# A change to a kernel

A Trainium2 kernel in raw Bass. Each change is traced through the code before it is run; then its result is given, and at the end why.

## The inputs

From the reference program:

~~~python
D_MODEL = 1024
BATCH = 1
SEQ = 512
DEPTH = 1
DEC_BATCH = 8
DEC_SEQ = 4
PAST_LEN = 1024
PAGE_SIZE = 128
D_CONV = D_MODEL // 2
CONV_W = 31
N_HEADS = 16
HEAD_DIM = D_MODEL // N_HEADS
N_KV_HEADS = 4
KV_GROUP = N_HEADS // N_KV_HEADS
IDX_HEADS = 8
IDX_DIM = 64
TOPK_MAX = 256
Q_BLOCK = 128
ROPE_THETA = 500000.0
ROPE_FRAC = 4
PEER_HEADS = 8
PEER_NKEYS = 128
PEER_N_EXPERTS = PEER_NKEYS * PEER_NKEYS
PEER_DQ = 128
PEER_TOPK = 16
PEER_BLOCK = 128
ALPHA = (2.0 * DEPTH) ** 0.25
BETA = (8.0 * DEPTH) ** -0.25
LN_EPS = 1e-5
kernel_name = 'gated_conformer_dsa_peer_decoder_step'
_gather_rows = jax.vmap(lambda a, i: jnp.take(a, i, axis=0))
_drawn_inputs = setup_inputs
def setup_inputs(seed: int = 0) -> dict:
    key = jax.random.key(seed)
    ks = jax.random.split(key, 24)
    n_pages = PAST_LEN // PAGE_SIZE
    n_used = DEC_BATCH * n_pages
    n_pool = n_used + max(1, n_used // 4)
    nrm = lambda k, shape: jax.random.normal(k, shape, dtype=jnp.float32)
    sizes, _ = _proj_layout()
    col_scale = jnp.concatenate([jnp.full((s,), sc, dtype=jnp.float32) for s, sc in
                                 zip(sizes, (1.0, 1.0, 1.0, BETA, 1.0, 1.0, 1.0, 1.0, 1.0))])
    page_table = jax.random.permutation(ks[0], n_pool)[:n_used].reshape(DEC_BATCH, n_pages).astype(jnp.int32)
    return {
        'x_prompt': nrm(ks[1], (BATCH, SEQ, D_MODEL)),
        'x_sample': nrm(ks[2], (DEC_BATCH, DEC_SEQ, D_MODEL)),
        'cache_k': nrm(ks[3], (n_pool, PAGE_SIZE, N_KV_HEADS, HEAD_DIM)),
        'cache_v': nrm(ks[4], (n_pool, PAGE_SIZE, N_KV_HEADS, HEAD_DIM)) * BETA,
        'cache_kidx': nrm(ks[5], (n_pool, PAGE_SIZE, IDX_DIM)),
        'state_conv': nrm(ks[6], (DEC_BATCH, CONV_W - 1, D_CONV)) * 0.5,
        'page_table': page_table,
        'w_in': nrm(ks[7], (D_MODEL, sum(sizes))) * D_MODEL ** -0.5 * col_scale,
        'conv_w': nrm(ks[8], (CONV_W, D_CONV)) * CONV_W ** -0.5,
        'conv_b': nrm(ks[9], (D_CONV,)) * 0.01,
        'conv_ln_g': 1.0 + 0.05 * nrm(ks[10], (D_CONV,)),
        'conv_ln_b': 0.01 * nrm(ks[11], (D_CONV,)),
        'w_conv_out': nrm(ks[12], (D_CONV, D_MODEL)) * D_CONV ** -0.5 * BETA,
        'w_out': nrm(ks[13], (D_MODEL, D_MODEL)) * D_MODEL ** -0.5 * BETA,
        'ln1_g': 1.0 + 0.05 * nrm(ks[14], (D_MODEL,)),
        'ln1_b': 0.01 * nrm(ks[15], (D_MODEL,)),
        'peer_w_query': nrm(ks[16], (D_MODEL, PEER_HEADS, PEER_DQ)) * D_MODEL ** -0.5,
        'peer_keys1': nrm(ks[17], (PEER_HEADS, PEER_NKEYS, PEER_DQ // 2)) * (PEER_DQ // 2) ** -0.5,
        'peer_keys2': nrm(ks[18], (PEER_HEADS, PEER_NKEYS, PEER_DQ // 2)) * (PEER_DQ // 2) ** -0.5,
        'peer_u': nrm(ks[19], (PEER_N_EXPERTS, D_MODEL)) * D_MODEL ** -0.5,
        'peer_v': nrm(ks[20], (PEER_N_EXPERTS, D_MODEL)) * BETA,
        'ln2_g': 1.0 + 0.05 * nrm(ks[21], (D_MODEL,)),
        'ln2_b': 0.01 * nrm(ks[22], (D_MODEL,)),
    }
def setup_inputs(seed=0):
    import zlib
    import numpy as np
    out = dict(_drawn_inputs(seed))
    spreads = {}
    factors = {'conv_b': 4.539, 'conv_ln_b': 6.29, 'ln2_b': 5.67}
    for name, (base, spread) in spreads.items():
        noise = np.random.default_rng([zlib.crc32(name.encode()), seed]).standard_normal(out[name].shape)
        drawn = base * np.exp(spread * noise) if base else spread * noise
        out[name] = __import__('jax').numpy.asarray(drawn.astype(out[name].dtype))
    for name, factor in factors.items():
        out[name] = (out[name] * factor).astype(out[name].dtype)
    return out
~~~

## The kernel

This version passes the check below. Parts that the changes do not touch are left out, as marked.

~~~python
from contextlib import ExitStack
import numpy as np
import concourse.bass as bass
from concourse import mybir
F32 = mybir.dt.float32
U32 = mybir.dt.uint32
I32 = mybir.dt.int32
ALU = mybir.AluOpType
ACT = mybir.ActivationFunctionType
AX = mybir.AxisListType
P = 128
D_MODEL = 1024
SEQ = 512
N_TILES = SEQ // P
DEC_BATCH, DEC_SEQ = 8, 4
N_SAMPLE = DEC_BATCH * DEC_SEQ
N_TOKENS = SEQ + N_SAMPLE
PAST_LEN, PAGE = 1024, 128
N_PAGES = PAST_LEN // PAGE
N_POOL = 80
D_CONV, CONV_W = 512, 31
N_HEADS, HEAD_DIM, N_KV = 16, 64, 4
# ... lines 23 to 25 left out
ROPE_THETA, ROPE_DIM = 500000.0, 16
# ... lines 27 to 29 left out
PEER_HEADS, PEER_NKEYS, PEER_DQ, PEER_TOPK = 8, 128, 128, 16
SLOTS = PEER_HEADS * PEER_TOPK
# ... lines 32 to 35 left out
KC = D_MODEL // P
# ... lines 37 to 49 left out
Z_COLS = Z_GA + D_MODEL
N_ROT = (Z_V - Z_Q) // HEAD_DIM
HEAD_AT = [(2 * (i // 8) + i % 2) * KV_GROUP + i // 2 % KV_GROUP for i in range(N_HEADS)]
BLK = 512
N_BLK = Z_COLS // BLK
BLK_REST = Z_COLS - N_BLK * BLK
RING = 4
CONV_PARAMS = CONV_W + 3
QB = 2 * DEC_SEQ
# ... lines 59 to 61 left out
def _build(nc, io, ctx):
# ... lines 63 to 77 left out
    def sb(name, cols, parts=P, dt=F32):
        return ctx.enter_context(nc.sbuf_tensor(name, [parts, cols], dt))
# ... lines 80 to 86 left out
    zt = sb("zt", Z_COLS)
    small = sb("small", 944)
    z_stage_b = sb("z_stage_b", BLK)
# ... lines 90 to 94 left out
    qT = queries[:, 0:2048]
    qiT = queries[:, 2048:3072]
    soft_score = sb("soft_score", 5 * SEQ)
    soft = soft_score[:, 0:2048]
    score = soft_score[:, 2048:2560]
    bias = sb("bias", SEQ)
# ... lines 101 to 104 left out
    uah = sb("uah", U_COLS + 2 * D_MODEL)
    uT = uah[:, 0:U_COLS]
    actT = uah[:, U_COLS:U_COLS + D_MODEL]
    h_t = uah[:, U_COLS + D_MODEL:]
    eidx = sb("eidx", SLOTS, dt=U32)
    gate = sb("gate", SLOTS)
    late = sb("late", 2 * D_MODEL + RING * P + 6 * SLOTS)
    y_v = late[:, 0:1024]
    h_u = late[:, 1024:2048]
    diag = late[:, 2048:2560]
    gelu_a = late[:, 2560:2688]
    dots = late[:, 2688:2816]
    w_v = late[:, 2816:2944]
    e_v = late[:, 2944:3072].bitcast(U32)
    e_u = late[:, 3072:3200].bitcast(U32)
    g_u = late[:, 3200:3328]
    rings = sb("rings", 2 * RING * D_MODEL)
    rope_tmp = soft[:, 0:2 * N_ROT * ROPE_DIM]
    bank = [ctx.enter_context(nc.psum_tensor(f"bank{i}", [P, BLK], F32)) for i in range(4)]
    acc = ctx.enter_context(nc.psum_tensor("acc", [P, D_MODEL], F32))
    wide = ctx.enter_context(nc.psum_tensor("wide", [P, D_MODEL], F32))
    s_bank = bank[0:2]
    t_bank = bank[2:4]
    zs = nc.dram_tensor("z_rows", (N_TILES + 1, P, Z_COLS), F32, kind="Internal").ap()
    att_s = nc.dram_tensor("att_sample", (DEC_BATCH, P, HEAD_DIM), F32, kind="Internal").ap()
# ... lines 130 to 140 stand in the diff
    pk = peer_keys[:, :].rearrange("p (h n) -> p h n", h=PEER_HEADS)
    cp = conv_p[:, :].rearrange("p (c n) -> p c n", c=CC)
    kT3 = kT[0:HEAD_DIM, :].rearrange("p (h n) -> p h n", h=N_KV)
    v3 = vrows[:, :].rearrange("p (t n) -> p t n", t=N_TILES)
    qT3 = qT[0:HEAD_DIM, :].rearrange("p (h n) -> p h n", h=N_HEADS)
    qiT3 = qiT[0:IDX_DIM, :].rearrange("p (h n) -> p h n", h=IDX_HEADS)
    sc2 = soft[:, 0:2 * SEQ].rearrange("p (b n) -> p b n", b=2)
    pt2 = soft[:, 2 * SEQ:4 * SEQ].rearrange("p (b n) -> p b n", b=2)
# ... lines 149 to 152 left out
    aT3 = actT[:, :].rearrange("p (c n) -> p c n", c=KC)
    u_ring = rings[:, 0:RING * D_MODEL].rearrange("p (r n) -> p r n", r=RING)
    v_ring = rings[:, RING * D_MODEL:].rearrange("p (r n) -> p r n", r=RING)
    dg = diag[:, :].rearrange("p (r n) -> p r n", r=RING)
    sk = zt[:, 0:2048].rearrange("p (h s n) -> p h s n", h=PEER_HEADS, s=2)
    cand = zt[:, 2048:4096].rearrange("p (h n) -> p h n", h=PEER_HEADS)
    onehot = qT[:, :].rearrange("p (x n) -> p x n", n=PEER_TOPK)
# ... lines 160 to 184 left out
    g_max = small[:, 96:104]
    g_sum = small[:, 104:112]
    g_inv = small[:, 112:120]
    logits = small[:, 256:384]
    key_bank = [*t_bank, *s_bank]
# ... lines 190 to 204 stand in the diff
    roped = sem("roped")
    rows_out = sem("rows_out")
    v_kept = sem("v_kept")
    transposed = sem("transposed")
    t_copied = sem("t_copied")
# ... lines 210 to 250 left out
    u_in = [sem(f"u_in{k}") for k in range(RING)]
    v_in = [sem(f"v_in{k}") for k in range(RING)]
# ... lines 253 to 289 left out
    smp_k = zt[:, 0:2 * K_COLS].rearrange("p (j n) -> p j n", j=2)
# ... lines 291 to 293 left out
    smp_e = vrows[0:N_SAMPLE, :].rearrange("p (b n) -> p b n", b=DEC_BATCH)
    smp_p = soft_score[:, 0:K_COLS]
    smp_ki = [soft_score[0:IDX_DIM, K_COLS:2 * K_COLS], zt[0:IDX_DIM, 2 * K_COLS:3 * K_COLS]]
    smp_wb = [soft_score[0:N_SAMPLE, 2056 + 32 * i:2088 + 32 * i] for i in range(2)]
# ... lines 298 to 300 left out
    smp_eb = soft_score[0:N_SAMPLE, 2312:2440]
    smp_o = soft_score[:, 2440:2504]
    smp_score = uah[0:N_SAMPLE, 0:K_COLS]
    smp_relu = uah[0:N_SAMPLE, K_COLS:2 * K_COLS]
# ... lines 305 to 309 left out
    smp_choose = queries[0:N_SAMPLE, 2816:3072]
    smp_sel = smp_choose.rearrange("p (b n) -> p b n", b=DEC_BATCH)
    smp_causal = small[0:N_SAMPLE, 168:168 + DEC_SEQ]
    smp_wi = small[0:N_SAMPLE, 160:168]
    smp_stat = small[:, 176:190]
    smp_acc3 = conv_acc[:, 0:CC * N_SAMPLE].rearrange("p (c b n) -> p c b n", c=CC, b=DEC_BATCH)
    smp_acc = conv_acc[:, 0:CC * N_SAMPLE].rearrange("p (c n) -> p c n", c=CC)
    page_s = small[0:1, 192:192 + DEC_BATCH * N_PAGES].bitcast(I32)
    def wait_apart(eng, semaphore, value):
        eng.wait_ge(semaphore, value)
        eng.sem_inc(passed, 1)
    S_T = N_TILES
    block = ctx.enter_context(nc.Block())
# ... lines 323 to 329 stand in the diff
    AT_S_SUM, AT_S_TOPK, AT_S_ATT, AT_S_TAIL = 0.04, 0.28, 0.66, 1.36
    S_IDX_STEP = (AT_S_TOPK - AT_S_SUM) / DEC_BATCH
    S_ATT_STEP = (AT_S_TAIL - AT_S_ATT) / DEC_BATCH
    def tail_at(x, n):
        return x if n == P else AT_S_TAIL + (x - AT_TAIL) * (2.0 - AT_S_TAIL) / (1.0 - AT_TAIL)
    class Strand:
        def __init__(self, pieces):
            self.pieces = pieces
            self.at = next(pieces, None)
        def step(self):
            self.at = next(self.pieces, None)
    def weave(front, slots, upto=None):
        while slots.at is not None or (front.at is not None and (upto is None or front.at < upto)):
            if slots.at is None or (front.at is not None and front.at < slots.at and (upto is None or front.at < upto)):
                front.step()
            else:
                slots.step()
    def nothing():
        return Strand(iter(()))
    @block.sync
    def _(sp):
# ... lines 351 to 365 stand in the diff
            sp.dma_start(rope[0:n, :], io["rope"][t, 0:n, :]).then_inc(z_loaded, 16)
        def norm_loads(t, n, x_rows):
            sp.wait_ge(hu_ready, t + 1)
            sp.dma_start(h_t[0:n, :], x_rows).then_inc(x_in, 16)
            sp.dma_start(ln_gb[0:n], io["ln1"].partition_broadcast(n)).then_inc(x_in, 16)
        def front(t):
            tile_loads(t, P)
            sp.dma_start(causal[:, :], io["causal"][t]).then_inc(z_loaded, 16)
            sp.wait_ge(u_ready, t + 1)
            sp.dma_start(io["conv_prompt"], zt[P - (CONV_W - 1):P, Z_A:Z_A + D_CONV]).then_inc(rows_out, 16)
            sp.wait_ge(roped, t + 1)
            sp.dma_start(io["k_prompt"][t], zt[:, Z_K:Z_K + D_KV]).then_inc(rows_out, 16)
            sp.dma_start(io["v_prompt"][t], zt[:, Z_V:Z_V + D_KV]).then_inc(rows_out, 16)
            sp.dma_start(io["kidx_prompt"][t], zt[:, Z_KI:Z_KI + IDX_DIM]).then_inc(rows_out, 16)
            sp.wait_ge(pv_mm, t * N_HEADS + N_HEADS)
            norm_loads(t, P, io["x_rows"][t])
# ... lines 382 to 386 left out
        def front_sample():
            n = N_SAMPLE
            yield 0.0
            tile_loads(S_T, n)
# ... lines 391 to 395 left out
            for h in range(IDX_HEADS):
                sp.dma_start(smp_wi[h * DEC_SEQ:(h + 1) * DEC_SEQ, :],
                             zs[S_T, 0:n, Z_WI + h].rearrange("(b q) -> q b", q=DEC_SEQ),
                             allow_slow_non_contiguous=True).then_inc(page_in, 16)
            sp.wait_ge(page_in, 16 * 12)
            sp.wait_ge(u_ready, S_T + 1)
            sp.dma_start(io["conv_sample"][:, CONV_W - 1 - DEC_SEQ:, :],
                         zt[0:n, Z_A:Z_A + D_CONV]).then_inc(rows_out, 16)
            sp.dma_start(io["conv_sample"][:, 0:CONV_W - 1 - DEC_SEQ, :],
                         io["state_conv"][:, DEC_SEQ:, :]).then_inc(rows_out, 16)
            sp.wait_ge(roped, S_T + 1)
            sp.dma_start(io["k_sample"], zt[0:n, Z_K:Z_K + D_KV]).then_inc(rows_out, 16)
            sp.dma_start(io["v_sample"], zt[0:n, Z_V:Z_V + D_KV]).then_inc(rows_out, 16)
            sp.dma_start(io["kidx_sample"], zt[0:n, Z_KI:Z_KI + IDX_DIM]).then_inc(rows_out, 16)
            sp.wait_ge(rows_out, 64 * N_TILES + 80)
            sp.wait_ge(t_copied, N_TILES * GROUPS + 5)
            def page(b, j):
                at = b * N_PAGES + j
                return sp.value_load(page_s[0:1, at:at + 1], min_val=0, max_val=N_POOL - 1)
# ... lines 415 to 421 left out
            for b in range(DEC_BATCH):
# ... lines 423 to 434 left out
                sp.dma_start(smp_v[0:DEC_SEQ, N_PAGES, :],
                             zs[S_T, b * DEC_SEQ:(b + 1) * DEC_SEQ, Z_V:Z_V + D_KV]).then_inc(kv_in, 16)
# ... lines 437 to 441 left out
            sp.dma_start(att_s[DEC_BATCH - 1], smp_o).then_inc(s_rows, 16)
            sp.wait_ge(s_rows, 16 * DEC_BATCH + 16)
            for b in range(DEC_BATCH):
                rows = att_s[b].rearrange("(h q) d -> q h d", q=QB)[0:DEC_SEQ]
                dst = zt[b * DEC_SEQ:(b + 1) * DEC_SEQ, Z_Q:Z_Q + D_MODEL].rearrange("q (h d) -> q h d", h=N_HEADS)
# ... lines 447 to 454 stand in the diff
        sample = Strand(front_sample())
        weave(sample, nothing(), 1.0)
        finish(N_TILES - 2, P, (N_TILES - 1) * SLOTS + RING, io["y_prompt"][N_TILES - 2])
        weave(sample, nothing())
        finish(N_TILES - 1, P, N_TILES * SLOTS + RING, io["y_prompt"][N_TILES - 1])
        n = N_SAMPLE
        sp.wait_ge(routed, S_T + 2)
# ... lines 462 to 467 left out
        for k in range(4):
            rows, cols = slice(n * k, n * (k + 1)), slice(Q_SLOTS * k, Q_SLOTS * (k + 1))
            sp.dma_start(e_u[rows, 0:Q_SLOTS], e_s[:, cols]).then_inc(scratch_in, 16)
            sp.dma_start(g_u[rows, 0:Q_SLOTS], g_s[:, cols]).then_inc(scratch_in, 16)
            sp.dma_start(h_u[rows, :], h_s).then_inc(scratch_in, 16)
        finish(S_T, n, N_TILES * SLOTS + Q_SLOTS + RING, io["y_sample"])
        sp.wait_ge(y_stored, 16 * (N_TILES + 2))
        sp.wait_ge(rows_out, 64 * N_TILES + 80)
    @block.gpsimd
    def _(pool):
        for dst in (uT, kT, kiT, vrows):
            nc.gpsimd.memset(dst, 0.0).then_inc(s_zero, 1)
# ... lines 480 to 485 stand in the diff
        pool.dma_start(iota16, io["iota16"]).then_inc(consts_in, 16)
        pool.dma_start(quarter, io["quarter"]).then_inc(consts_in, 16)
        pool.wait_ge(s_zero, 5)
        def keep_values(t):
            pool.wait_ge(z_loaded, 48 * t + 48)
            nc.gpsimd.tensor_copy(v3[:, t, :], zt[:, Z_V:Z_V + D_KV]).then_inc(v_kept, 1)
        def hand_over(u, v):
            if v is not None:
                pool.wait_ge(dotted, v * SLOTS + SLOTS + RING)
                wait_apart(pool, summed, v * SLOTS + RING)
# ... lines 496 to 504 left out
        def fetch(ring, place, table, numbers, s, done):
            offs = bass.IndirectOffsetOnAxis(ap=numbers[:, s:s + 1], axis=0)
            nc.gpsimd.indirect_dma_start(ring[:, place, :], None, table, offs).then_inc(done[place], 16)
        def fetch_u(u, s):
            wait_apart(pool, dotted, u * SLOTS + s + 1)
            fetch(u_ring, s % RING, io["peer_u"], e_u, s, u_in)
        def fetch_v(v, s):
# ... lines 512 to 514 left out
            fetch(v_ring, s % RING, io["peer_v"], e_v, s, v_in)
        def fetches(u, v, n):
            for s in range(n + LAG):
                if u is not None and s < n:
                    fetch_u(u, s)
# ... lines 520 to 535 stand in the diff
        with pool.Fori(1, N_TILES - 1) as t:
            hand_over(t, t - 1)
            for s in range(N_STEPS):
                if s < SLOTS:
                    fetch_u(t, s)
# ... lines 541 to 545 left out
        for s in range(N_STEPS):
# ... lines 547 to 550 left out
            if s == 2:
                pool.wait_ge(routed, S_T + 1)
# ... lines 553 to 558 left out
        for s in range(Q_SLOTS):
            fetch_u(S_T, s)
        pool.wait_ge(dotted, S_T * SLOTS + Q_SLOTS + RING)
        pool.wait_ge(summed, S_T * SLOTS + RING)
        nc.gpsimd.tensor_copy(e_v, e_u).then_inc(ev_ready, 1)
        pool.wait_ge(ev_ready, S_T + 1)
        for s in range(Q_SLOTS):
            fetch_v(S_T, s)
# ... lines 567 to 601 stand in the diff
            nc.scalar.activation(zt[0:n, Z_GC:], zt[0:n, Z_GC:], ACT.Sigmoid).then_inc(gates_ready, 1)
        def copy_group(g, dst, src):
            act.wait_ge(transposed, g + 1)
            nc.scalar.copy(dst, src).then_inc(t_copied, 1)
        def deviation(number, n):
            act.wait_ge(var_ready, number + 1)
            nc.scalar.activation(rstd[0:n, :], mean_var[0:n, 1:2], ACT.Sqrt).then_inc(std_ready, 1)
        def tail(t, n):
# ... lines 610 to 619 left out
            for r in range(2):
                yield tail_at(0.552 + 0.003 * r, n)
                act.wait_ge(m_trans, 2 * t + r + 1)
                nc.scalar.copy(aT3[:, 4 * r:4 * r + 4, 0:n], quarters(t_bank[r])).then_inc(m_copied, 1)
# ... lines 624 to 626 left out
            for r in range(2):
                yield tail_at(0.642 + 0.003 * r, n)
                act.wait_ge(h_trans, 2 * t + r + 1)
                nc.scalar.copy(aT3[:, 4 * r:4 * r + 4, 0:n], quarters(t_bank[r])).then_inc(h_copied, 1)
            for r in range(2):
                yield tail_at(0.675 + 0.023 * r, n)
                act.wait_ge(pq_mm, 2 * t + r + 1)
                nc.scalar.copy(qhT[:, 4 * r:4 * r + 4, 0:n], quarters(s_bank[r])).then_inc(pq_copied, 1)
# ... lines 635 to 645 left out
        def front(t):
            yield 0.0
            gates(t, P)
            here = bass.ds(t * P, P)
            t_view = [b[:, :].rearrange("p (c n) -> p c n", c=4) for b in t_bank]
            yield 0.025
            copy_group(t * GROUPS, kT3[:, :, here], t_view[0][0:HEAD_DIM])
            copy_group(t * GROUPS + 1, kiT[0:IDX_DIM, here], t_bank[1][0:IDX_DIM, 0:P])
            for g in range(2):
                yield 0.03
                copy_group(t * GROUPS + 2 + g, qiT3[:, 4 * g:4 * g + 4, :], t_view[g % 2][0:IDX_DIM])
            for g in range(4):
                yield 0.035 + 0.002 * g
                copy_group(t * GROUPS + 4 + g, qT3[:, 4 * g:4 * g + 4, :], t_view[g % 2][0:HEAD_DIM])
            chain.link(nc.scalar.copy(uT3[:, :, 0:CONV_W - 1], uT3[:, :, P:P + CONV_W - 1]))
            chain.restart()
            copy_group(t * GROUPS + 8, uT3[:, :, CONV_W - 1:], t_view[0])
            for h in range(IDX_HEADS):
                yield AT_IDX + 0.005 * h + 0.001
                act.wait_ge(idx_mm, t * IDX_HEADS + h + 1)
                if h >= 2:
                    act.wait_ge(idx_used, t * IDX_HEADS + h - 1)
                nc.scalar.activation(sc2[:, h % 2, :], s_bank[h % 2][:, :], ACT.Relu).then_inc(idx_relu, 1)
            def exp(h):
                act.wait_ge(maxed, t * N_HEADS + h + 1)
                nc.scalar.activation(sc2[:, h % 2, :], sc2[:, h % 2, :], ACT.Exp, bias=neg_max[:, h:h + 1],
                                     scale=ATT_SCALE, accum_out=row_sum[:, HEAD_AT[h]:HEAD_AT[h] + 1]).then_inc(exped, 1)
            yield AT_ATT
            exp(0)
            for h in range(N_HEADS):
                if h + 1 < N_HEADS:
                    yield AT_ATT + (h + 1) * HEAD_STEP
                    exp(h + 1)
                yield AT_ATT + (h + 1.05) * HEAD_STEP
                act.wait_ge(p_trans, t * N_HEADS + h + 1)
                if h >= 2:
                    act.wait_ge(pv_mm, t * N_HEADS + h - 1)
                nc.scalar.copy(pt2[:, h % 2, :], t_bank[h % 2][:, :]).then_inc(p_copied, 1)
            yield from tail(t, P)
        def front_sample():
# ... lines 686 to 704 left out
            act.sem_inc(s_idx_mm, 2)
            act.sem_inc(s_idx_sum, 2)
            act.sem_inc(s_pv, 1)
            act.sem_inc(s_idx_relu, 1)
            act.sem_inc(s_o, 1)
            act.sem_inc(s_rows, 16)
            qi_all = smp_qiT.rearrange("p (h n) -> p h n", h=IDX_HEADS)
            for b in range(DEC_BATCH):
# ... lines 713 to 716 left out
                nc.scalar.copy(smp_qi[b % 2], qi_all[:, :, new]).then_inc(s_new, 1)
# ... lines 718 to 724 left out
            for b in range(DEC_BATCH):
                new = slice(b * DEC_SEQ, (b + 1) * DEC_SEQ)
                at = AT_S_ATT + b * S_ATT_STEP
                yield at
                act.wait_ge(s_pv, b + 1)
                for half in range(2):
                    rows = slice(HEAD_DIM * half, HEAD_DIM * (half + 1))
                    nc.scalar.copy(smp_qbd[rows, :, 32 * half:32 * half + 32].rearrange("p j (h q) -> p j h q", q=QB),
                                   smp_qall[rows, :, :, b * DEC_SEQ:b * DEC_SEQ + QB])
                nc.scalar.copy(smp_eb, smp_e[:, b, :])
                nc.scalar.copy(smp_k[:, :, PAST_LEN:], smp_knew[:, :, new]).then_inc(s_qbd, 1)
                yield at + 0.45 * S_ATT_STEP
                act.wait_ge(s_max, b + 1)
                pieces = ((s_bank[0][:, :], 0), (s_bank[1][:, :], BLK), (t_bank[0][:, 0:DEC_SEQ], 2 * BLK))
                for j, (src, col) in enumerate(pieces):
                    last = nc.scalar.activation(smp_p[:, col:col + src.shape[1]], src, ACT.Exp, bias=smp_stat[:, 4:5],
                                                scale=ATT_SCALE, accum_out=smp_stat[:, 5 + j:6 + j])
                last.then_inc(s_exp, 1)
                for j, (src, lo, hi) in enumerate(((t_bank[1], 0, 4), (wide[:, 0:BLK], 4, 8))):
                    yield at + (0.6 + 0.05 * j) * S_ATT_STEP
                    act.wait_ge(s_pt, b * 3 + j + 1)
                    nc.scalar.copy(smp_pt[:, lo:hi, :], src[:, :].rearrange("p (t n) -> p t n", t=4)).then_inc(s_ptc, 1)
                act.wait_ge(s_pt, b * 3 + 3)
                nc.scalar.copy(smp_pt[0:DEC_SEQ, 8, :], wide[0:DEC_SEQ, BLK:BLK + P]).then_inc(s_ptc, 1)
            yield from tail(S_T, n)
        def hand_over(u, v, n=SLOTS, total=None):
            if v is not None:
                act.wait_ge(dotted, v * SLOTS + SLOTS + RING if total is None else total)
                nc.scalar.activation(gelu_a[:, 0:n], dots[:, 0:n], ACT.Gelu).then_inc(gelued, 1)
            if u is not None:
# ... lines 755 to 757 left out
                nc.scalar.copy(h_u, h_t).then_inc(hu_ready, 1)
            if v is not None:
                act.wait_ge(weighted, v + 1)
        def diagonals(v, n, lag, m, weights_id):
            for s in range(n):
                yield (s + lag - 1) / N_STEPS
                act.wait_ge(summed, v * SLOTS + s + 1)
                nc.scalar.activation(dg[:, s % RING, 0:m], weights_id, ACT.Copy,
                                     scale=w_v[:, s:s + 1]).then_inc(diag_ready, 1)
        def finish(v, n):
            act.wait_ge(var2_ready, v + 1)
# ... lines 769 to 777 stand in the diff
            finish(t - 1, P)
        hand_over(N_TILES - 1, N_TILES - 2)
        sample = Strand(front_sample())
        weave(sample, Strand(diagonals(N_TILES - 2, SLOTS, LAG, P, ident[:, :])), 1.0)
        finish(N_TILES - 2, P)
        hand_over(None, N_TILES - 1)
        weave(sample, Strand(1 + x for x in diagonals(N_TILES - 1, SLOTS, 0, P, ident[:, :])))
        finish(N_TILES - 1, P)
        hand_over(None, S_T, Q_SLOTS, S_T * SLOTS + Q_SLOTS + RING)
        weave(nothing(), Strand(diagonals(S_T, Q_SLOTS, 0, N_SAMPLE, quarter)))
        finish(S_T, N_SAMPLE)
# ... lines 789 to 802 stand in the diff
                project(i, r, BLK)
# ... lines 804 to 811 stand in the diff
                if g >= 2:
                    pe.wait_ge(z_copied_b, g - 1)
                for c in range(KC):
                    if c == KC // 2:
                        yield (g + 0.5) / N_GROUPS_B
# ... lines 817 to 822 stand in the diff
            last.then_inc(transposed, 1)
        def product(dst, n, lhs, rhs, chunks, done, lo, hi):
            for half in range(2):
                for c in range(chunks):
                    yield lo + (hi - lo) * (half * chunks + c) / (2 * chunks)
                    last = nc.tensor.matmul(dst[0:n, half * BLK:(half + 1) * BLK], lhs[:, c, 0:n],
                                            rhs[:, c, half * BLK:(half + 1) * BLK], start=(c == 0),
                                            stop=(c == chunks - 1))
# ... lines 831 to 837 left out
        def tail(t, n):
# ... lines 839 to 856 left out
            halves(zt[:, Z_GC:Z_GC + D_MODEL], n, m_trans)
            yield tail_at(0.558, n)
            pe.wait_ge(m_copied, 2 * t + 2)
            yield from product(wide, n, aT3, wou, KC, out_mm, tail_at(0.56, n), tail_at(0.618, n))
# ... lines 861 to 865 left out
            for r in range(2):
                for h in range(4):
                    yield tail_at(0.65 + 0.006 * (4 * r + h), n)
                    for c in range(KC):
                        col = (4 * r + h) * PEER_DQ
# ... lines 871 to 875 left out
            for j in range(4):
                rows = slice(64 * (j % 2), 64 * (j % 2) + 64)
# ... lines 878 to 882 left out
        def front(t):
# ... lines 884 to 938 left out
        def front_sample():
# ... lines 940 to 942 left out
            pe.wait_ge(roped, S_T + 1)
# ... lines 944 to 977 left out
            for b in range(DEC_BATCH):
                at = AT_S_ATT + b * S_ATT_STEP
# ... lines 980 to 983 left out
                for i, (dst, _, col, width) in enumerate(spans):
# ... lines 985 to 988 left out
                    for j in range(2):
                        last = nc.tensor.matmul(dst[64 * j:64 * j + 64, 0:width], smp_qbd[:, j, :],
                                                smp_k[:, j, col:col + width], start=False, stop=(j == 1),
                                                skip_group_check=True)
                last.then_inc(s_qk, 1)
                yield at + 0.5 * S_ATT_STEP
                pe.wait_ge(s_exp, b + 1)
                for dst, lo in ((t_bank[1], 0), (wide, 4)):
                    for j in range(4):
                        last = nc.tensor.transpose(dst[:, j * P:(j + 1) * P], smp_p[:, (lo + j) * P:(lo + j + 1) * P],
                                                   ident[:, :])
                    last.then_inc(s_pt, 1)
                nc.tensor.transpose(wide[0:DEC_SEQ, BLK:BLK + P], smp_p[:, PAST_LEN:], ident[:, :]).then_inc(s_pt, 1)
                yield at + 0.7 * S_ATT_STEP
# ... lines 1003 to 1005 left out
                for j in range(N_PAGES + 1):
                    rows = P if j < N_PAGES else DEC_SEQ
                    last = nc.tensor.matmul(wide[:, BLK:BLK + D_KV], smp_pt[0:rows, j, :], smp_v[0:rows, j, :],
                                            start=(j == 0), stop=(j == N_PAGES))
                last.then_inc(s_pv, 1)
            yield from tail(S_T, n)
        def experts(v, n, lag, m):
            for s in range(n):
                yield (s + lag) / N_STEPS
                if s == 0:
                    pe.wait_ge(acc_taken, v + 1)
                    for half in range(2):
                        nc.tensor.matmul(acc[0:m, half * BLK:(half + 1) * BLK], zero[:, 0:m], wou[:, half, 0:BLK],
                                         start=True, stop=False, skip_group_check=True)
                pe.wait_ge(v_in[s % RING], v * (16 * SLOTS // RING) + s // RING * 16 + 16)
                pe.wait_ge(diag_ready, v * SLOTS + s + 1)
                for half in range(2):
                    last = nc.tensor.matmul(acc[0:m, half * BLK:(half + 1) * BLK], dg[:, s % RING, 0:m],
                                            v_ring[:, s % RING, half * BLK:(half + 1) * BLK], start=False,
                                            stop=False, skip_group_check=True)
                last.then_inc(summed, 1)
        pe.sem_inc(summed, RING)
# ... lines 1028 to 1034 stand in the diff
        weave(sample, Strand(experts(N_TILES - 2, SLOTS, LAG, P)), 1.0)
        weave(sample, Strand(1 + x for x in experts(N_TILES - 1, SLOTS, 0, P)))
        weave(nothing(), Strand(experts(S_T, Q_SLOTS, 0, N_SAMPLE)))
    @block.vector
    def _(dve):
        chain = Chain(dve, dve_chain)
        V = nc.vector
        def rotate(t, n):
            dve.wait_ge(z_loaded, 48 * t + 48)
            dve.wait_ge(sig_b, t + 1)
            V.tensor_tensor(zt[0:n, Z_A:Z_A + D_CONV], zt[0:n, Z_A:Z_A + D_CONV], zt[0:n, Z_B:Z_B + D_CONV],
                            ALU.mult).then_inc(u_ready, 1)
            x = zt[0:n, Z_Q:Z_V].rearrange("p (h d) -> p h d", d=HEAD_DIM)[:, :, 0:ROPE_DIM]
            half = ROPE_DIM // 2
# ... lines 1049 to 1051 left out
            sin = [rope[0:n, ROPE_DIM + half * k:ROPE_DIM + half * (k + 1)].unsqueeze(1).to_broadcast([n, N_ROT, half])
                   for k in range(2)]
            V.tensor_tensor(with_cos, x, cos, ALU.mult)
            V.tensor_tensor(with_sin[:, :, 0:half], x[:, :, half:], sin[0], ALU.mult)
            chain.link(V.tensor_tensor(with_sin[:, :, half:], x[:, :, 0:half], sin[1], ALU.mult))
            V.tensor_tensor(x, with_cos, with_sin, ALU.add).then_inc(roped, 1)
        def take_top(values, rounds, lo, hi):
            top = top8[0:values.shape[0], :]
            for k in range(rounds):
                yield lo + (hi - lo) * k / rounds
                chain.link(V.max(top, values))
                if k % 2 == 0 and values.shape[1] > BLK:
                    yield lo + (hi - lo) * (k + 0.5) / rounds
                chain.link(V.match_replace(values, top, values, TAKEN))
        def norm(dst, src, n, width, number, second=False):
            st, mv, rs = (f_stats, f_mean_var, f_rstd) if second else (stats, mean_var, rstd)
            k = width // BLK
            for i in range(k):
                m = chain.mark(V.bn_stats(st[0:n, 6 * i:6 * i + 6], src[0:n, i * BLK:(i + 1) * BLK]))
# ... lines 1071 to 1077 left out
        def tail(t, n):
# ... lines 1079 to 1115 left out
            for hd in range(PEER_HEADS):
                yield tail_at(0.84 + 0.01 * hd, n)
                s, lo = cand[0:n, hd, :], PEER_TOPK * hd
# ... lines 1119 to 1156 left out
        def front(t):
# ... lines 1158 to 1207 left out
        def front_sample():
# ... lines 1209 to 1243 left out
            for b in range(DEC_BATCH):
# ... lines 1245 to 1257 left out
                for g in range(N_KV):
                    rows = slice(32 * g, 32 * g + 32)
# ... lines 1260 to 1266 left out
        def keep_h(v, m):
            V.tensor_scalar(y_v[0:m, :], h_u[0:m, :], ALPHA, None, ALU.mult).then_inc(hu_read, 1)
        def weigh(v, n):
# ... lines 1270 to 1272 left out
            dve.wait_ge(summed, v * SLOTS + RING)
            V.tensor_tensor(w_v[:, 0:n], gelu_a[:, 0:n], g_u[:, 0:n], ALU.mult).then_inc(weighted, 1)
        def products(u, n):
            for s in range(n):
# ... lines 1277 to 1279 left out
                dve.wait_ge(u_in[s % RING], u * (16 * SLOTS // RING) + s // RING * 16 + 16)
# ... lines 1281 to 1283 left out
        def finish(v, n, total):
# ... lines 1285 to 1287 left out
            V.tensor_tensor(y, y_v[0:n, :], acc[0:n, :], ALU.add).then_inc(acc_taken, 1)
# ... lines 1289 to 1294 left out
        dve.sem_inc(dotted, RING)
        dve.sem_inc(acc_taken, 1)
        dve.sem_inc(routed, 1)
# ... lines 1298 to 1302 left out
        with dve.Fori(1, N_TILES - 1) as t:
            keep_h(t - 1, P)
            weigh(t - 1, SLOTS)
            weave(Strand(front(t + 1)), Strand(products(t, SLOTS)))
            finish(t - 1, P, t * SLOTS + RING)
        keep_h(N_TILES - 2, P)
        weigh(N_TILES - 2, SLOTS)
        sample = Strand(front_sample())
        weave(sample, Strand(products(N_TILES - 1, SLOTS)), 1.0)
        finish(N_TILES - 2, P, (N_TILES - 1) * SLOTS + RING)
        keep_h(N_TILES - 1, P)
        weigh(N_TILES - 1, SLOTS)
        weave(sample, nothing())
        finish(N_TILES - 1, P, N_TILES * SLOTS + RING)
        dve.wait_ge(scratch_in, 16 * 20)
        weave(nothing(), Strand(products(S_T, Q_SLOTS)))
        keep_h(S_T, N_SAMPLE)
        weigh(S_T, Q_SLOTS)
        finish(S_T, N_SAMPLE, S_T * SLOTS + Q_SLOTS + RING)
def _rope_tables():
    half = ROPE_DIM // 2
    inv = np.power(np.float32(ROPE_THETA), -np.arange(half, dtype=np.float32) / np.float32(half)).astype(np.float32)
    pos = np.zeros((N_TILES + 1, P), np.float32)
    pos[:N_TILES] = np.arange(SEQ).reshape(N_TILES, P)
    pos[N_TILES, :N_SAMPLE] = PAST_LEN + np.arange(N_SAMPLE) % DEC_SEQ
    angle = (pos[:, :, None] * inv).astype(np.float32)
    cos, sin = np.cos(angle), np.sin(angle)
    return np.concatenate([cos, cos, -sin, sin], -1).astype(np.float32)
def kernel(**inputs):
    import concourse.bacc as bacc
    from concourse.bass_utils import run_bass_kernel_spmd
    a = {k: np.asarray(v) for k, v in inputs.items()}
    f = np.float32
    def chunks(w):
        c = w.shape[0] // P
        return np.ascontiguousarray(w.reshape(c, P, -1).transpose(1, 0, 2).reshape(P, -1))
# ... lines 1339 to 1345 stand in the diff
    qi0 = v0 + D_KV
    ki0 = qi0 + IDX_HEADS * IDX_DIM
    wi0 = ki0 + IDX_DIM
    w = a["w_in"]
    q_cols = [w[:, q0 + h * HEAD_DIM:q0 + (h + 1) * HEAD_DIM] for h in HEAD_AT]
    w = np.concatenate([w[:, :q0], *q_cols, w[:, k0:v0], w[:, qi0:wi0], w[:, v0:qi0], w[:, wi0:]], 1)
    wb = w[:, :N_BLK * BLK].reshape(KC, P, N_BLK, BLK).transpose(2, 1, 0, 3)
    conv_params = np.concatenate([a["conv_w"], a["conv_b"][None], a["conv_ln_g"][None], a["conv_ln_b"][None]], 0).T
    keys = np.concatenate([a["peer_keys1"].transpose(2, 0, 1), a["peer_keys2"].transpose(2, 0, 1)], 0)
    state = np.zeros((DEC_BATCH, CONV_W - 1 + DEC_SEQ, D_CONV), f)
    state[:, :CONV_W - 1] = a["state_conv"]
    query, key = np.arange(SEQ).reshape(N_TILES, P, 1), np.arange(SEQ)
    causal = np.where(key <= query, f(0), f(MASKED)).astype(f)
    n = np.arange(N_SAMPLE)
    causal_sample = np.where(np.arange(DEC_SEQ)[None] <= (n % DEC_SEQ)[:, None], f(0), f(MASKED)).astype(f)
# ... lines 1361 to 1369 stand in the diff
        "w_conv_out": chunks(a["w_conv_out"]),
        "w_out": chunks(a["w_out"]),
        "w_query": chunks(a["peer_w_query"].reshape(D_MODEL, -1)),
        "peer_keys": np.ascontiguousarray(keys.reshape(P, -1)),
        "conv_params": chunks(np.ascontiguousarray(conv_params)),
        "ln1": np.stack([a["ln1_g"], a["ln1_b"]]),
        "ln2": np.stack([a["ln2_g"], a["ln2_b"]]),
# ... lines 1377 to 1379 left out
        "spread": np.ascontiguousarray(spread.reshape(N_SAMPLE, -1)),
        "choose": np.ascontiguousarray(choose.reshape(N_SAMPLE, -1)),
        "ident": np.eye(P, dtype=f),
        "iota16": np.tile(np.arange(PEER_TOPK, dtype=f), (P, 1)),
        "quarter": np.tile(np.eye(N_SAMPLE, dtype=f), (4, 1)),
        "page_table": a["page_table"].reshape(1, -1),
        "state_T": chunks(np.ascontiguousarray(state.transpose(2, 0, 1).reshape(D_CONV, -1))),
        "state_conv": a["state_conv"],
        "cache_kT": np.ascontiguousarray(
            a["cache_k"].reshape(N_POOL, PAGE, 2, P).transpose(0, 3, 2, 1).reshape(N_POOL, P, -1)),
        "cache_v": a["cache_v"].reshape(N_POOL, PAGE, D_KV),
        "kidx_T": np.ascontiguousarray(a["cache_kidx"].transpose(0, 2, 1)),
# ... lines 1392 to 1394 left out
    outputs = {
        "y_prompt": (N_TILES, P, D_MODEL),
        "y_sample": (N_SAMPLE, D_MODEL),
# ... lines 1398 to 1401 left out
        "k_sample": (N_SAMPLE, D_KV),
        "v_sample": (N_SAMPLE, D_KV),
        "kidx_sample": (N_SAMPLE, IDX_DIM),
# ... lines 1405 to 1407 left out
    io = {}
    for name, array in arrays.items():
        io[name] = nc.dram_tensor(name, array.shape, mybir.dt.from_np(array.dtype), kind="ExternalInput").ap()
    for name, shape in outputs.items():
        io[name] = nc.dram_tensor(name, shape, F32, kind="ExternalOutput").ap()
# ... lines 1413 to 1426 left out
~~~

## The check

Each version is built for the chip and then run in the instruction-level simulator with its race detector on. The run must end, and the outputs must be finite and agree with the reference within bounds. A version can fail by a data race, a semaphore race, a deadlock, NaN or inf, wrong values, a read of memory that it has not written, or a refusal by the build. The simulator fills memory that was never written with NaN and refuses most reads of bytes that still belong to an earlier tile.

## Change 1, to the kernel above

~~~diff
--- before.py
+++ after.py
@@ -130,11 +130,13 @@
     e_s = nc.dram_tensor("e_sample", (N_SAMPLE, SLOTS), U32, kind="Internal").ap()
     g_s = nc.dram_tensor("g_sample", (N_SAMPLE, SLOTS), F32, kind="Internal").ap()
     h_s = nc.dram_tensor("h_sample", (N_SAMPLE, D_MODEL), F32, kind="Internal").ap()
-    N_A = P + N_SAMPLE
-    xT_a = zt[:, 0:KC * N_A].rearrange("p (c n) -> p c n", c=KC)
-    xT_b = late[:, 0:KC * (SEQ - P)].rearrange("p (c n) -> p c n", c=KC)
+    xT_a = zt[:, 0:KC * P].rearrange("p (c n) -> p c n", c=KC)
+    xT_b = late[:, 0:2 * KC * P].rearrange("p (c n) -> p c n", c=KC)
+    xT_c = [y_v.rearrange("p (c n) -> p c n", c=KC),
+            diag[:, 0:KC * N_SAMPLE].rearrange("p (c n) -> p c n", c=KC)]
+    w_halves = rings[:, RING * D_MODEL:].rearrange("p (r c n) -> p r c n", r=2, c=KC // 2)
     w_ring = rings[:, :].rearrange("p (r c n) -> p r c n", r=2, c=KC)
-    z_stage = qT.rearrange("p (s n) -> p s n", s=4)
+    z_stage = qT[:, 0:2 * BLK].rearrange("p (s n) -> p s n", s=2)
     wco = w_conv_out[:, :].rearrange("p (c n) -> p c n", c=CC)
     wou = w_out[:, :].rearrange("p (c n) -> p c n", c=KC)
     wqu = w_query[:, :].rearrange("p (c n) -> p c n", c=KC)
@@ -190,15 +192,22 @@
     def sem(name):
         return ctx.enter_context(nc.semaphore(name))
     xT_in = sem("xT_in")
+    xT_b_in = sem("xT_b_in")
+    xT_c_in = sem("xT_c_in")
     w_in = [sem("w_in0"), sem("w_in1")]
     w_in_b = [sem("w_in_b0"), sem("w_in_b1")]
+    w_in_c = [sem("w_in_c0"), sem("w_in_c1")]
     consts_in = sem("consts_in")
     projected = sem("projected")
     z_copied = sem("z_copied")
-    z_stored = [sem(f"z_stored{k}") for k in range(4)]
+    z_stored = [sem(f"z_stored{k}") for k in range(2)]
     projected_b = sem("projected_b")
     z_copied_b = sem("z_copied_b")
     z_stored_b = sem("z_stored_b")
+    projected_c = sem("projected_c")
+    z_copied_c = sem("z_copied_c")
+    z_stored_c = sem("z_stored_c")
+    half_used = sem("half_used")
     z_loaded = sem("z_loaded")
     sig_b = sem("sig_b")
     u_ready = sem("u_ready")
@@ -323,7 +332,8 @@
     GROUPS = 9
     LAG = 6
     N_STEPS = SLOTS + LAG
-    N_GROUPS_B = 3 * (N_BLK + 1)
+    N_GROUPS_B = 2 * (N_BLK + 1)
+    HALF_EVERY = SLOTS // (2 * N_BLK + 2)
     Q_SLOTS = SLOTS // 4
     AT_IDX, AT_TOPK, AT_ATT, AT_TAIL, AT_PEER = 0.05, 0.09, 0.20, 0.48, 0.71
     HEAD_STEP = (AT_TAIL - AT_ATT) / N_HEADS
@@ -351,15 +361,15 @@
         sp.dma_start(xT_a, io["xT_a"]).then_inc(xT_in, 16)
         for r in range(2):
             sp.dma_start(w_ring[:, r], io["w_in"][r]).then_inc(w_in[r], 16)
-        sp.dma_start(xT_b, io["xT_b"]).then_inc(xT_in, 16)
         with sp.Fori(1, N_BLK // 2) as i:
             for r in range(2):
-                sp.wait_ge(projected, (i * 2 + (r - 1)) * 2)
+                sp.wait_ge(projected, i * 2 + (r - 1))
                 sp.dma_start(w_ring[:, r], io["w_in"][i * 2 + r]).then_inc(w_in[r], 16)
-        sp.wait_ge(projected, (N_BLK - 1) * 2)
+        sp.wait_ge(projected, N_BLK - 1)
         sp.dma_start(w_ring[:, 0, :, 0:BLK_REST], io["w_in_rest"]).then_inc(w_in[0], 16)
-        for k in range(4):
-            sp.wait_ge(z_stored[k], 16 * (N_BLK // 2 + 1) + 16 * (k < 2))
+        sp.dma_start(xT_b, io["xT_b"]).then_inc(xT_b_in, 16)
+        for k in range(2):
+            sp.wait_ge(z_stored[k], 16 * (N_BLK // 2 + 1) + 16 * (k < 1))
         def tile_loads(t, n):
             sp.wait_ge(routed, t + 1)
             sp.dma_start(zt[0:n, :], zs[t, 0:n, :]).then_inc(z_loaded, 16)
@@ -447,8 +457,12 @@
                 sp.dma_start(dst, rows).then_inc(scratch_in, 16)
             norm_loads(S_T, n, io["x_rows"][S_T, 0:n, :])
         front(0)
+        sp.wait_ge(projected_b, N_GROUPS_B)
+        for j in range(2):
+            sp.dma_start(xT_c[j], io[f"xT_c{j}"]).then_inc(xT_c_in, 16)
         sp.wait_ge(z_stored_b, 16 * N_GROUPS_B)
         front(1)
+        sp.wait_ge(z_stored_c, 16 * N_GROUPS_B)
         with sp.Fori(1, N_TILES - 1) as t:
             front(t + 1)
             finish(t - 1, P, t * SLOTS + RING, io["y_prompt"][t - 1])
@@ -480,6 +494,7 @@
         nc.gpsimd.memset(zero, 0.0).then_inc(s_zero, 1)
         for s_ in (eu_ready, gu_ready):
             pool.sem_inc(s_, 1)
+        pool.wait_ge(w_in[1], 16)
         for dst, src in ((ident, "ident"), (conv_p, "conv_params"), (w_conv_out, "w_conv_out"), (w_out, "w_out"),
                          (w_query, "w_query"), (peer_keys, "peer_keys")):
             pool.dma_start(dst[:, :], io[src]).then_inc(consts_in, 16)
@@ -520,16 +535,32 @@
                 if v is not None and s >= LAG:
                     fetch_v(v, s - LAG)
         keep_values(0)
-        pool.wait_ge(projected, 2 * (N_BLK + 1))
+        pool.wait_ge(projected, N_BLK + 1)
         for i in range(N_BLK + 1):
             if i >= 2:
-                pool.wait_ge(projected_b, 3 * (i - 1))
+                pool.wait_ge(projected_b, 2 * (i - 1))
             dst, src = (w_ring[:, i % 2], io["w_in"][i]) if i < N_BLK else (w_ring[:, i % 2, :, 0:BLK_REST],
                                                                             io["w_in_rest"])
             pool.dma_start(dst, src).then_inc(w_in_b[i % 2], 16)
         pool.wait_ge(projected_b, N_GROUPS_B)
+        def fetch_half(k):
+            i, half = k // 2, k % 2
+            if i >= 1:
+                if half == 0:
+                    pool.wait_ge(half_used, i)
+                else:
+                    pool.wait_ge(projected_c, 2 * i)
+            rows = slice(KC // 2 * half, KC // 2 * (half + 1))
+            if i < N_BLK:
+                pool.dma_start(w_halves[:, half], io["w_in"][i][:, rows, :]).then_inc(w_in_c[half], 16)
+            else:
+                pool.dma_start(w_halves[:, half, :, 0:BLK_REST], io["w_in_rest"][:, rows, :]).then_inc(w_in_c[half], 16)
+        fetch_half(0)
+        fetch_half(1)
         hand_over(0, None)
         for s in range(SLOTS):
+            if s % HALF_EVERY == HALF_EVERY - 1 and s // HALF_EVERY < 2 * N_BLK:
+                fetch_half(s // HALF_EVERY + 2)
             fetch_u(0, s)
             if s == 6:
                 keep_values(1)
@@ -567,35 +598,34 @@
     @block.scalar
     def _(act):
         chain = Chain(act, act_chain)
-        act.sem_inc(z_copied, 4)
-        for k in range(4):
+        act.sem_inc(z_copied, 2)
+        for k in range(2):
             act.sem_inc(z_stored[k], 16)
         act.sem_inc(y_stored, 16)
         act.sem_inc(hu_ready, 1)
         def store_block(i, r, width):
-            for j, (t, n) in enumerate(((0, P), (S_T, N_SAMPLE))):
-                k = 2 * r + j
-                act.wait_ge(projected, i * 4 + k + 1)
-                act.wait_ge(z_stored[k], i * 16 + 16)
-                nc.scalar.copy(z_stage[0:n, k, 0:width], bank[k][0:n, 0:width]).then_inc(z_copied, 1)
-                act.wait_ge(z_copied, i * 4 + k + 5)
-                act.dma_start(zs[t, 0:n, bass.ds(i * (2 * BLK) + r * BLK, width)],
-                              z_stage[0:n, k, 0:width]).then_inc(z_stored[k], 16)
+            act.wait_ge(projected, i * 2 + (r + 1))
+            act.wait_ge(z_stored[r], i * 16 + 16)
+            nc.scalar.copy(z_stage[:, r, 0:width], bank[r][:, 0:width]).then_inc(z_copied, 1)
+            act.wait_ge(z_copied, i * 2 + (r + 3))
+            act.dma_start(zs[0, :, bass.ds(i * (2 * BLK) + r * BLK, width)],
+                          z_stage[:, r, 0:width]).then_inc(z_stored[r], 16)
         with act.Fori(0, N_BLK // 2) as i:
             store_block(i, 0, BLK)
             store_block(i, 1, BLK)
         store_block(N_BLK // 2, 0, BLK_REST)
-        def store_blocks_b():
+        def store_blocks(first, ready, copied, stored):
             for g in range(N_GROUPS_B):
-                yield (g + 0.8) / N_GROUPS_B
-                i, t = g // 3, 1 + g % 3
+                yield (g + 1.4) / N_GROUPS_B
+                i, t = g // 2, first + g % 2
+                n = P if t < S_T else N_SAMPLE
                 width = BLK if i < N_BLK else BLK_REST
-                act.wait_ge(projected_b, g + 1)
+                act.wait_ge(ready, g + 1)
                 if g:
-                    act.wait_ge(z_stored_b, 16 * g)
-                nc.scalar.copy(z_stage_b[:, 0:width], acc[:, g % 2 * BLK:g % 2 * BLK + width]).then_inc(z_copied_b, 1)
-                act.wait_ge(z_copied_b, g + 1)
-                act.dma_start(zs[t, :, i * BLK:i * BLK + width], z_stage_b[:, 0:width]).then_inc(z_stored_b, 16)
+                    act.wait_ge(stored, 16 * g)
+                nc.scalar.copy(z_stage_b[0:n, 0:width], acc[0:n, g % 2 * BLK:g % 2 * BLK + width]).then_inc(copied, 1)
+                act.wait_ge(copied, g + 1)
+                act.dma_start(zs[t, 0:n, i * BLK:i * BLK + width], z_stage_b[0:n, 0:width]).then_inc(stored, 16)
         def gates(t, n):
             act.wait_ge(z_loaded, 48 * t + 48)
             nc.scalar.activation(zt[0:n, Z_B:Z_B + D_CONV], zt[0:n, Z_B:Z_B + D_CONV], ACT.Sigmoid).then_inc(sig_b, 1)
@@ -769,9 +799,10 @@
             nc.scalar.activation(f_rstd[0:n, :], f_mean_var[0:n, 1:2], ACT.Sqrt).then_inc(std2_ready, 1)
         act.wait_ge(consts_in, 128)
         act.wait_ge(s_zero, 5)
-        weave(Strand(front(0)), Strand(store_blocks_b()))
+        weave(Strand(front(0)), Strand(store_blocks(1, projected_b, z_copied_b, z_stored_b)))
         hand_over(0, None)
-        weave(Strand(front(1)), nothing())
+        act.wait_ge(z_stored_b, 16 * N_GROUPS_B)
+        weave(Strand(front(1)), Strand(store_blocks(3, projected_c, z_copied_c, z_stored_c)))
         with act.Fori(1, N_TILES - 1) as t:
             hand_over(t, t - 1)
             weave(Strand(front(t + 1)), Strand(diagonals(t - 1, SLOTS, LAG, P, ident[:, :])))
@@ -789,14 +820,12 @@
     @block.tensor
     def _(pe):
         def project(i, r, width):
-            for j, (col, n) in enumerate(((0, P), (P, N_SAMPLE))):
-                k = 2 * r + j
-                pe.wait_ge(z_copied, i * 4 + k + 1)
-                for c in range(KC):
-                    last = nc.tensor.matmul(bank[k][0:n, 0:width], xT_a[:, c, col:col + n],
-                                            w_ring[:, r, c, 0:width], start=(c == 0), stop=(c == KC - 1))
-                last.then_inc(projected, 1)
-        pe.wait_ge(xT_in, 32)
+            pe.wait_ge(z_copied, i * 2 + (r + 1))
+            for c in range(KC):
+                last = nc.tensor.matmul(bank[r][:, 0:width], xT_a[:, c, :], w_ring[:, r, c, 0:width], start=(c == 0),
+                                        stop=(c == KC - 1))
+            last.then_inc(projected, 1)
+        pe.wait_ge(xT_in, 16)
         with pe.Fori(0, N_BLK // 2) as i:
             for r in range(2):
                 pe.wait_ge(w_in[r], i * 16 + 16)
@@ -804,8 +833,9 @@
         pe.wait_ge(w_in[0], 16 * (N_BLK // 2) + 16)
         project(N_BLK // 2, 0, BLK_REST)
         def project_b():
+            pe.wait_ge(xT_b_in, 16)
             for g in range(N_GROUPS_B):
-                i, t = g // 3, g % 3
+                i, t = g // 2, g % 2
                 width = BLK if i < N_BLK else BLK_REST
                 yield g / N_GROUPS_B
                 pe.wait_ge(w_in_b[i % 2], 16 * (i // 2) + 16)
@@ -817,6 +847,28 @@
                     last = nc.tensor.matmul(acc[:, g % 2 * BLK:g % 2 * BLK + width], xT_b[:, c, t * P:(t + 1) * P],
                                             w_ring[:, i % 2, c, 0:width], start=(c == 0), stop=(c == KC - 1))
                 last.then_inc(projected_b, 1)
+        def project_c():
+            for k in range(2 * (N_BLK + 1)):
+                i, half = k // 2, k % 2
+                width = BLK if i < N_BLK else BLK_REST
+                yield k / N_GROUPS_B
+                if k == 0:
+                    pe.wait_ge(xT_c_in, 32)
+                    pe.wait_ge(z_copied_b, N_GROUPS_B)
+                pe.wait_ge(w_in_c[half], 16 * i + 16)
+                for j, n in enumerate((P, N_SAMPLE)):
+                    if j:
+                        yield (k + 0.5) / N_GROUPS_B
+                    if half == 0 and i:
+                        pe.wait_ge(z_copied_c, 2 * (i - 1) + j + 1)
+                    for c in range(KC // 2):
+                        last = nc.tensor.matmul(acc[0:n, j * BLK:j * BLK + width], xT_c[j][:, KC // 2 * half + c, :],
+                                                w_halves[:, half, c, 0:width], start=(half == 0 and c == 0),
+                                                stop=(half == 1 and c == KC // 2 - 1))
+                    if half == 1:
+                        last.then_inc(projected_c, 1)
+                if half == 0:
+                    last.then_inc(half_used, 1)
         def transpose_group(dst, parts, n, width):
             for i, part in enumerate(parts):
                 last = nc.tensor.transpose(dst[0:width, i * n:(i + 1) * n], part, ident[0:n, 0:n])
@@ -1028,7 +1080,7 @@
         pe.wait_ge(consts_in, 128)
         pe.wait_ge(s_zero, 5)
         weave(Strand(front(0)), Strand(project_b()))
-        weave(Strand(front(1)), nothing())
+        weave(Strand(front(1)), Strand(project_c()))
         with pe.Fori(1, N_TILES - 1) as t:
             weave(Strand(front(t + 1)), Strand(experts(t - 1, SLOTS, LAG, P)))
         sample = Strand(front_sample())
@@ -1339,7 +1391,7 @@
     x = np.zeros((N_TILES + 1, P, D_MODEL), f)
     x[:N_TILES] = a["x_prompt"].reshape(N_TILES, P, D_MODEL)
     x[N_TILES, :N_SAMPLE] = a["x_sample"].reshape(N_SAMPLE, D_MODEL)
-    tokens = x.reshape(-1, D_MODEL)[:N_TOKENS]
+    tokens = x.reshape(-1, D_MODEL)
     q0 = 2 * D_CONV
     k0 = q0 + N_HEADS * HEAD_DIM
     v0 = k0 + D_KV
@@ -1361,9 +1413,13 @@
     batch, row_q = np.arange(DEC_BATCH), np.arange(P) % QB % DEC_SEQ
     spread = (n[:, None, None] == batch[None, :, None] * DEC_SEQ + row_q[None, None, :]).astype(f)
     choose = (n[None, None, :] == batch[None, :, None] * DEC_SEQ + (n % DEC_SEQ)[:, None, None]).astype(f)
+    def tokens_T(lo, hi):
+        return chunks(np.ascontiguousarray(tokens[lo:hi].T)).reshape(P, KC, -1)
     arrays = {
-        "xT_a": chunks(np.ascontiguousarray(np.concatenate([tokens[:P], tokens[SEQ:]]).T)).reshape(P, KC, -1),
-        "xT_b": chunks(np.ascontiguousarray(tokens[P:SEQ].T)).reshape(P, KC, -1),
+        "xT_a": tokens_T(0, P),
+        "xT_b": tokens_T(P, 3 * P),
+        "xT_c0": tokens_T(3 * P, SEQ),
+        "xT_c1": tokens_T(SEQ, SEQ + N_SAMPLE),
         "x_rows": x,
         "w_in": np.ascontiguousarray(wb),
         "w_in_rest": np.ascontiguousarray(w[:, N_BLK * BLK:].reshape(KC, P, -1).transpose(1, 0, 2)),
~~~

### Trace

1. Hunks in order.
- Views: `xT_a` shrinks to 128 tokens. `xT_b` is late[0:2048]. `xT_c` is `y_v` plus `diag[:, 0:256]`. `w_halves` is the v half of `rings`. `z_stage` has two slots.
- Semaphores: xT_b_in, xT_c_in, w_in_c, projected_c, z_copied_c, z_stored_c and half_used are new. z_stored drops to two.
- Constants: `N_GROUPS_B` becomes 2*(N_BLK+1), and `HALF_EVERY` is new.
- SP: one group per block, `xT_b` loaded later, `xT_c` loaded after front(0), and a z_stored_c wait before the loop.
- Pool: a w_in[1] wait, projected thresholds halved, and `fetch_half` among the tile-0 fetches.
- ACT: `store_block` handles one tile, and `store_blocks` runs twice.
- PE: `project` handles one tile, `project_b` two, and `project_c` is woven with front(1).
- Host: xT_b, xT_c0 and xT_c1 are sliced to match.

2. Sizes. Z_COLS = 1024+1024+256+256+512+64+8+1024+1024 = 5192, so N_BLK = 10 and BLK_REST = 72. N_GROUPS_B = 22 and HALF_EVERY = 128//22 = 5. `w_halves` is 2·4·512 = 4096 columns, exactly the v half. `xT_c[1]` is 8·32 = 256 columns, inside `diag`'s 512. Host slices are 128, 256, 128 and 32 tokens. Shapes close.

3. First projection. PE waits z_copied ≥ 2i+r+1 with a preset of 2, so block 0 passes at 1. ACT waits projected ≥ 2i+r+1, and then z_copied ≥ 2i+r+3 after its copy. SP refills slot r at i=1 after projected ≥ 1 (r=0) or 2 (r=1), and the rest block after 10. Stores: slot 0 makes six and slot 1 five. With the preset the totals are 112 and 96, and SP waits 16·6+16 = 112 and 96. Closed.

4. Could `pool.wait_ge(w_in[1], 16)` be met by mixed increments? The second load on w_in[1] is issued only after projected ≥ 2, which follows PE consuming the first. Only the first load makes the 16. Closed.

5. project_b. `xT_b_in` has its own wait. Pool refills slot i%2 after projected_b ≥ 2(i-1), meaning block i-2 is used. ACT drains g before PE reuses acc half g%2 through z_copied_b ≥ g-1. SP loads xT_c over xT_b only after projected_b ≥ 22. ACT writes `h_u` after its weave has waited for all 22. Closed.

6. project_c counts. PE waits w_in_c[half] ≥ 16i+16. Pool loads half k of block i after half_used ≥ i or projected_c ≥ 2i, so each slot has been read. For i ≥ 1, PE waits z_copied_c ≥ 2(i-1)+j+1, so the bank is copied before `start`. The two sums sit in separate banks, so neither `start` clears the other's bits. Values close.

7. Is acc copied before experts(0) zeroes it? SP waits z_stored_c ≥ 352 before tile 2 is loaded. roped for tile 2 follows that load, and PE's early front(2) transposes need it. experts(0) begins at 6/134 = 0.045, after the 0.02 step. Closed.

8. Are `w_halves` free before fetch_v(0, 0)? It comes after fetch_u(1, 6), which waits dotted ≥ 135, so products of tile 1 exist. Those read `h_u`, which ACT copies after waiting for all of projected_c. The exact waits in `products` are left out, but the data dependency leads there.

9. Is `y_v` free when DVE runs keep_h(0)? Its printed body has no wait, and PE's last read of xT_c[0] is at 21/22. Whether ACT's last tail step lies after its store at 21.4/22 = 0.973 is in left-out lines. DVE may order itself through that step or not. This stays an open race candidate.

10. Does `fetch_half` in the pool stream create a wait cycle? Pool runs `if s % HALF_EVERY == HALF_EVERY - 1 ...: fetch_half(s // HALF_EVERY + 2)` before `fetch_u(0, s)`. At s = 5m+4 it waits until half m is consumed (half_used for even m, projected_c for odd m). PE emits that increment after its step at (m+0.5)/22. DVE's product s needs `u_in[s % RING]`, which fetch_u(0, s) behind that wait provides.

11. First trip, m=0: s=4, product 4 near 4/134 = 0.030, PE at 0.5/22 = 0.023. PE is ahead. At m=1: 0.067 against 0.068, with no heavy front step between. The yield inside `products` is left out; the paired streams use s/N_STEPS, and s/SLOTS gives nearly the same.

12. Middle trip, m=10: s=54, product 54 near 54/134 = 0.403 (0.422 by s/SLOTS). PE must first reach 10.5/22 = 0.477. The positions drift apart because 5/134 = 0.037 per half is less than 1/22 = 0.045.

13. What must PE run between 0.42 and 0.477? Attention heads: AT_ATT + h·0.0175 puts heads 13, 14 and 15 at 0.4275, 0.445 and 0.4625. Transposing head 14's weights needs ACT's `exp(14)`, which runs `act.wait_ge(maxed, t * N_HEADS + h + 1)`. `neg_max` is made from the row maximum, a VectorE reduction. The two-deep `sc2` allows at most a head or so of lead. With DVE placed at the matching point of its front, it reaches maxed(14) only after product 54.

14. The cycle: DVE waits for u_in of slot 54, Pool waits for half_used ≥ 6, PE waits for exped of a head, ACT waits for maxed, and maxed comes later in DVE's stream. Could the ring absorb it? fetch_u(0, s) runs at most four ahead of dotted, and 54 itself has not been issued. Could the prefetch of two halves absorb it? Pool's wait concerns half m, whose data is already present, so PE is stopped by program order only.

15. Smaller m: m=5 gives s=29 at 0.216 against PE 0.25, with p_trans of head 1 in between. That is likely already a stop. The last, m=19, gives s=99 at 0.739 against 0.886. The Trainium skill's architecture page describes engines as separate instruction streams meeting only at semaphores, so nothing reorders around these waits.

16. Weighing: step 9 is a possible race at the end of front(1). Steps 10 to 15 stop the program earlier, inside front(1), on every schedule, provided `products` is spread evenly as its partner streams are. The forecast is a deadlock during attention of tile 1.

Verdict before the run: it deadlocks (chance of passing: 17 in 100).

### Result

The version deadlocked.

~~~text
DeadlockException: Deadlock detected!
simulate(): machine quiescent with 48 timeline(s) still parked — deadlock:
  core 0 I-10064: parked on SemWait { wait: SyncWait { sync_type: semaphore, id: 137, ant_name: Some("p_copied"), wait_mode: sem_ge_imm, wait_value: Some(18), wait_reg: None }, receive_overhead_ns: 29 }
  core 0 I-114: parked on SemWait { wait: SyncWait { sync_type: semaphore, id: 138, ant_name: Some("pv_mm"), wait_mode: sem_ge_imm, wait_value: Some(32), wait_reg: None }, receive_overhead_ns: 0 }
  core 0 I-14525: parked on SemWait { wait: SyncWait { sync_type: semaphore, id: 171, ant_name: Some("u_in1"), wait_mode: sem_ge_imm, wait_value: Some(128), wait_reg: None }, receive_overhead_ns: 7 }
[cut]
~~~

## Trying a fix

Step 15 found it at m=5: `u_in1` 128 is VectorE's product 29, `p_copied` 18 TensorE's head 1 of tile 1. A repair must pace `fetch_half` to `project_c`. Step 9's open reuse of `y_v` is ordered too, by one VectorE wait. The message is cut.

~~~diff
--- before.py
+++ after.py
@@ -334,5 +334,5 @@
     N_STEPS = SLOTS + LAG
     N_GROUPS_B = 2 * (N_BLK + 1)
-    HALF_EVERY = SLOTS // (2 * N_BLK + 2)
+    HALF_EVERY = SLOTS // (2 * N_BLK)
     Q_SLOTS = SLOTS // 4
     AT_IDX, AT_TOPK, AT_ATT, AT_TAIL, AT_PEER = 0.05, 0.09, 0.20, 0.48, 0.71
@@ -560,6 +560,6 @@
         hand_over(0, None)
         for s in range(SLOTS):
-            if s % HALF_EVERY == HALF_EVERY - 1 and s // HALF_EVERY < 2 * N_BLK:
-                fetch_half(s // HALF_EVERY + 2)
+            if s % HALF_EVERY == HALF_EVERY - 1 and 1 <= s // HALF_EVERY <= 2 * N_BLK:
+                fetch_half(s // HALF_EVERY + 1)
             fetch_u(0, s)
             if s == 6:
@@ -1353,4 +1353,5 @@
         weave(Strand(front(1)), Strand(products(0, SLOTS)))
         chain.restart()
+        dve.wait_ge(projected_c, N_GROUPS_B)
         with dve.Fori(1, N_TILES - 1) as t:
             keep_h(t - 1, P)
~~~

Halves 2 to 21 are now issued at s = 6m+11, from 11 to 125. TensorE releases half m near slot 6.1m+3, six to eight slots earlier, and needs half m+2 near 6.1m+12, when product 6m+6 suffices. Both directions keep slack of some slots. The VectorE wait for 22 comes after all products of tile 0, so it closes no cycle. The left-out yields of `products` and the tails remain the risk, with a race hidden so far. Chance of passing: 80 in 100.

The patched version passed the check.

The run confirms that the new pacing ends the deadlock; the patched version was not run on a chip. The patch cures the fault and keeps the three-way split. Its slot margins guess at left-out VectorE lines; that the new wait comes after all products of tile 0 is printed, since `weave` runs both strands to their end before it. The wait on `projected_c` asks for 22, although 21 already covers TensorE's last read of `xT_c[0]`, which is `y_v`; the 22nd increment covers `xT_c[1]`, in `diag`, which `keep_h(0)` does not write. No run tested the wait alone, and left-out lines may already order the two, so it may be more order than needed.

## Why change 1 failed

The deciding rule comes from the code: a wait placed ahead of a fetch in Pool's stream holds that fetch and everything behind it. The architecture overview of the Trainium skill gives each engine its own stream, synchronised only by semaphores, so a chip would hang too; not run. Before the change, all of Pool's block loads stood ahead of `hand_over(0, None)`, so no refill wait lay between two `fetch_u(0, s)`.

The trace in hindsight. The forecast was right. Steps 10 and 15 decided it: step 10 found the refill wait ahead of `fetch_u`, and step 15's m=5 is the reported stop. Steps 12 to 14 worked the case m=10; the run ended earlier, at slot 29.

Step 3 is false in "the rest block after 10": the line is `sp.wait_ge(projected, N_BLK - 1)`, which is 9.

Steps 11 to 15 rested on the left-out yield of `products` and VectorE's `front`. The result bears out a stop at slot 29, but does not show the exact yields. Step 9's `y_v` doubt is not settled: the failing run stopped earlier, and the patched version adds a VectorE wait for all of `projected_c` before `keep_h(0)`, so its pass does not show whether the failing version's placement was safe.

To carry over. When a refill wait is inserted into a fetch stream that feeds one engine, compare its position with the woven position of the increment it needs on the other engine, at every trip and not only the first; 5/134 per half against 1/22 drifts into a cycle.
